# A change to a kernel

A Trainium2 kernel in Tile. Each change is traced through the code before it is run; then its result is given, and at the end why.

## The inputs

From the reference program:

~~~python
D_MODEL = 1024
BATCH = 1
SEQ = 1024
DEPTH = 1
MIX_WIDTH = D_MODEL
CONV_CH = MIX_WIDTH // 2
RWKV_CH = MIX_WIDTH - CONV_CH
RWKV_HEAD = 64
RWKV_HEADS = RWKV_CH // RWKV_HEAD
CONV_WIDTH = 31
LORA_W = 64
LORA_A = 64
LORA_G = 128
RWKV_PROJ = 3 * RWKV_CH + LORA_W + LORA_A + LORA_G
IN_PROJ = 2 * CONV_CH + RWKV_PROJ
RWKV_SPLITS = [RWKV_CH, 2 * RWKV_CH, 3 * RWKV_CH, 3 * RWKV_CH + LORA_W, 3 * RWKV_CH + LORA_W + LORA_A]
PEER_HEADS = 8
PEER_NKEYS = 128
PEER_EXPERTS = PEER_NKEYS * PEER_NKEYS
PEER_DQ = 256
PEER_TOPK = 16
PEER_CHUNK = 128
RMS_EPS = 1e-6
LN_EPS = 1e-5
GN_EPS = 64e-5
kernel_name = 'hymba_conv_rwkv7_peer_adaln_block'
F32 = jnp.float32
_drawn_inputs = setup_inputs
def setup_inputs(seed: int = 0) -> dict:
    key = jax.random.key(seed)
    ks = iter(jax.random.split(key, 32))
    def nrm(shape, scale):
        return scale * jax.random.normal(next(ks), shape, jnp.float32)
    def gain(shape):
        return 1.0 + nrm(shape, 0.02)
    L = DEPTH
    return {
        'x': nrm((BATCH, SEQ, D_MODEL), 1.0),
        'c': nrm((BATCH, D_MODEL), 1.0),
        'ada_w': nrm((L, D_MODEL, 6 * D_MODEL), D_MODEL ** -0.5),
        'ada_b': nrm((L, 6 * D_MODEL), 0.02),
        'norm_mix_g': gain((L, D_MODEL)),
        'w_in': nrm((L, D_MODEL, IN_PROJ), D_MODEL ** -0.5),
        'conv_dw_w': nrm((L, CONV_WIDTH, CONV_CH), CONV_WIDTH ** -0.5),
        'conv_dw_b': nrm((L, CONV_CH), 0.02),
        'conv_ln_w': gain((L, CONV_CH)),
        'conv_ln_b': nrm((L, CONV_CH), 0.02),
        'rwkv_mu': jax.random.uniform(next(ks), (L, RWKV_PROJ), jnp.float32),
        'rwkv_w0': jax.random.uniform(next(ks), (L, RWKV_CH), jnp.float32, -6.0, 1.0),
        'rwkv_w2': nrm((L, LORA_W, RWKV_CH), 0.5 * LORA_W ** -0.5),
        'rwkv_a0': nrm((L, RWKV_CH), 0.1),
        'rwkv_a2': nrm((L, LORA_A, RWKV_CH), 0.5 * LORA_A ** -0.5),
        'rwkv_g2': nrm((L, LORA_G, RWKV_CH), LORA_G ** -0.5),
        'rwkv_k_k': 0.85 + nrm((L, RWKV_CH), 0.02),
        'rwkv_k_a': gain((L, RWKV_CH)),
        'rwkv_r_k': nrm((L, RWKV_HEADS, RWKV_HEAD), 0.1),
        'rwkv_gn_w': gain((L, RWKV_CH)),
        'rwkv_gn_b': nrm((L, RWKV_CH), 0.02),
        'w_out': nrm((L, MIX_WIDTH, D_MODEL), MIX_WIDTH ** -0.5),
        'norm_ffn_g': gain((L, D_MODEL)),
        'peer_w_q': nrm((L, D_MODEL, PEER_HEADS * PEER_DQ), D_MODEL ** -0.5),
        'peer_sub_keys': nrm((L, PEER_HEADS, 2, PEER_NKEYS, PEER_DQ // 2), (PEER_DQ // 2) ** -0.5),
        'peer_u': nrm((L, PEER_EXPERTS, D_MODEL), D_MODEL ** -0.5),
        'peer_v': nrm((L, PEER_EXPERTS, D_MODEL), (PEER_HEADS * PEER_TOPK) ** -0.5),
        'final_g': gain((D_MODEL,)),
    }
def setup_inputs(seed=0):
    import zlib
    import numpy as np
    out = dict(_drawn_inputs(seed))
    spreads = {}
    factors = {'ada_b': 3.018,
     'norm_mix_g': 5.505,
     'conv_dw_b': 64.0,
     'conv_ln_w': 64.0,
     'conv_ln_b': 64.0,
     'rwkv_w2': 18.248,
     'rwkv_a0': 5.381,
     'rwkv_k_k': 24.2,
     'rwkv_k_a': 3.486,
     'rwkv_gn_w': 64.0,
     'rwkv_gn_b': 64.0,
     'norm_ffn_g': 64.0,
     'final_g': 9.455,
     'peer_w_q': 3.251,
     'peer_sub_keys': 3.223,
     'peer_u': 3.934,
     'peer_v': 3.241}
    for name, (base, spread) in spreads.items():
        noise = np.random.default_rng([zlib.crc32(name.encode()), seed]).standard_normal(out[name].shape)
        drawn = base * np.exp(spread * noise) if base else spread * noise
        out[name] = __import__('jax').numpy.asarray(drawn.astype(out[name].dtype))
    for name, factor in factors.items():
        out[name] = (out[name] * factor).astype(out[name].dtype)
    return out
~~~

## The kernel

This version passes the check below. Parts that the changes do not touch are left out, as marked.

~~~python
import math
from contextlib import ExitStack
import concourse.bass as bass
import concourse.tile as tile
from concourse import mybir
from concourse.masks import make_identity
from concourse._compat import with_exitstack
F32 = mybir.dt.float32
F32R = mybir.dt.float32r
I32 = mybir.dt.int32
U32 = mybir.dt.uint32
AF = mybir.ActivationFunctionType
# ... lines 13 to 20 left out
C = 64
NH = 8
TOPK = 16
def _groups():
    out, ends, n = [], [], 0
    for lo, hi in ((0, TOPK // 2), (TOPK // 2, TOPK)):
        for a in range(hi):
            b0, b1 = lo // (a + 1), hi // (a + 1)
            if b0 == b1:
                continue
# ... lines 31 to 47 left out
               ("dw_w", 4 * TAPS), ("ada_b", 48)):
    COLS[_n] = (_o, _w)
    _o += _w
NCOL = _o
MACROS = [128, 128, 256, 256, 256]
GATHER = (0, 2, 6, 7)
GE = 4
RUN_EXPERTS = True
# ... lines 56 to 66 stand in the diff
    __slots__ = ("eng", "fn", "a", "k", "outs", "ins", "dur", "lag", "dma")
    def __init__(self, eng, fn, a, k, outs, ins, dur, lag, dma=0.0):
        self.eng, self.fn, self.a, self.k, self.outs, self.ins = eng, fn, a, k, outs, ins
        self.dur, self.lag, self.dma = dur, lag, dma
class Wait:
    __slots__ = ("cond",)
    def __init__(self, cond):
        self.cond = cond
# ... lines 75 to 81 left out
class Eng:
    def __init__(self, name, eng):
        self._n, self._e = name, eng
    def __getattr__(self, m):
        fn = getattr(self._e, m)
        n = self._n
        def make(*a, **k):
            aps = [x for x in a if _isap(x)] + [x for x in k.values() if _isap(x)]
            out = k.get("out", a[0] if a else None)
            outs = [out.name]
            if n == "PE":
                mov = a[2] if len(a) > 2 else k["in_"]
                cols = _free(mov)
                st = a[1]
                cols = max(cols, _free(st))
                if m == "transpose" or (int(st.shape[0]) <= 64 and _free(st) <= 64):
                    dur = cols * 0.85
                elif mov.dtype == F32:
                    dur = cols * 1.68
                else:
                    dur = max(cols * 0.422, 107)
# ... lines 103 to 122 left out
                if "accum_out" in k or m == "tensor_tensor_reduce":
# ... lines 124 to 137 left out
class Issue:
# ... lines 139 to 145 left out
        self.over = set()
        self.by = {}
        self.bias = {}
        self.ahead = {}
# ... lines 150 to 152 left out
    def tile(self, pool, shape, dt, name, tag, bufs):
        t = pool.tile(shape, dt, name=name, tag=tag, bufs=bufs)
        ring = self.rings.setdefault((id(pool), tag), [])
        if len(ring) >= bufs:
            old = ring.pop(0)
            self.wr[t.name] = self.ac.get(old, 0.0)
            self.by[t.name] = None
        ring.append(t.name)
        return t
# ... lines 162 to 178 left out
        if op.dma and self.cur in self.lead and self.lead[self.cur]():
# ... lines 180 to 190 left out
    def transfer(self, ready, dur):
# ... lines 192 to 195 left out
        for i in range(len(busy)):
            s = max(ready, busy[i][1])
            if i + 1 == len(busy) or s + dur <= busy[i + 1][0]:
                break
# ... lines 200 to 204 left out
    def go(self, streams, until=None):
        until = until or (lambda: all(u in self.over for u in streams))
        heads = self.heads
        while not until():
            best, moved = None, False
            for st in streams:
                if st in self.over:
                    continue
                h = heads.get(st)
                while h is None or (isinstance(h, Wait) and h.cond()):
                    h = next(st, self)
                    moved = True
                    if h is self:
                        self.over.add(st)
                        break
                heads[st] = h
                if h is self or isinstance(h, Wait):
                    continue
                s = self.start(h) + self.bias.get((st, h.eng), 0.0)
                if best is None or s < best[0] - 1e-9:
                    best = (s, st)
            if best is None and moved:
                continue
            if best is None:
                assert until(), "streams wait for each other: " + " ".join(u.__name__ for u in streams if u not in self.over)
                break
            st = self.cur = best[1]
# ... lines 232 to 238 stand in the diff
    V, A, PE, G = Eng("DVE", nc.vector), Eng("ACT", nc.scalar), Eng("PE", nc.tensor), Eng("POOL", nc.gpsimd)
    def LD(out, in_):
        nb = _free(out) * 4 * int(out.shape[0])
        return Op("SP", nc.sync.dma_start, (out, in_), {}, [out.name], [in_.name, out.name], 60, 0, dma=nb / 360.0)
# ... lines 243 to 249 stand in the diff
    psumD = ctx.enter_context(tc.tile_pool(name="psumD", bufs=1, space=PSUM))
    psumC = ctx.enter_context(tc.tile_pool(name="psumC", bufs=1, space=PSUM))
    sel = ctx.enter_context(tc.tile_pool(name="sel", bufs=1))
    first = ExitStack()
    const1 = first.enter_context(tc.tile_pool(name="const1", bufs=1))
    act = first.enter_context(tc.tile_pool(name="act", bufs=1))
    rw = first.enter_context(tc.tile_pool(name="rw", bufs=1))
    gts = first.enter_context(tc.tile_pool(name="gts", bufs=1))
    psum = first.enter_context(tc.tile_pool(name="psum", bufs=1, space=PSUM))
    def tl(pool, shape, name, tag=None, bufs=1, dt=F32):
        return iss.tile(pool, shape, dt, name, tag or name, bufs)
    def pA():
        return tl(psum, [128, 512], "pA", bufs=PSA)
    def pB(shape=(128, 4, 128)):
        return tl(psum, list(shape), "pB", bufs=3)
    def pC():
        return tl(psumC, [128, 512], "pC", bufs=1)
# ... lines 267 to 270 left out
    def dump(name, ap):
        if dbg is not None and name in dbg:
            nc.sync.dma_start(dbg[name], ap)
    NT = sum(MACROS) // 128
    GT_ = [i for i in range(NT) if i in GATHER]
    DT_ = [i for i in range(NT) if i not in GATHER]
    ND = len(DT_)
    NTD = 128 * ND
    WB = 4
    SB = 2
    XB = 3
    CB = {}
    done = DoneDict(xblk=0, taps=0, s=0, sused=0, xs=0, yin=0, ymt=0, conv=0, B=0, ym=0, sel=0, ada=0, fetch=0, used=0, lock=0, G=0)
    def soonest(*ways):
        return min(ways, key=lambda w: iss.free.get(w[-2]._n, 0.0) + w[-1])[0]
# ... lines 286 to 293 left out
    ident = const.tile([128, 128], F32, name="ident")
# ... lines 295 to 304 left out
    vec.tensor_scalar(oneh64, oneh, 1.0 / 64, None, op0=ALU.mult)
    def select(out, src, pattern, base, cm, op, fill=0.0):
        gps.affine_select(out=out, in_=src, pattern=pattern, base=base, channel_multiplier=cm,
# ... lines 308 to 310 left out
    scr = iss.tile(gat, [128, 128], F32, "scr", "row", ROWS)
    scr2 = iss.tile(gat, [128, 128], F32, "scr2", "row", ROWS)
# ... lines 313 to 325 left out
    for half in range(2):
        hs = slice(64 * half, 64 * half + 64)
        select(scr2[:, 0:C], scr[:, 0:C], [[1, C]], 64 * half, -1, ALU.is_gt)
        vec.tensor_copy(gmask[hs, 0, :], scr2[hs, 0:C])
        select(scr2[:, C:2 * C], scr[:, C:2 * C], [[1, C]], 64 * half, -1, ALU.is_ge)
        vec.tensor_copy(gmask[hs, 1, :], scr2[hs, C:2 * C])
    idc = const1.tile([128, C], F32, name="idc")
    vec.tensor_copy(idc[0:64], ident[0:64, 0:64])
    vec.tensor_copy(idc[64:128], ident[64:128, 64:128])
    NLEV = int(math.log2(C))
    lmask = const1.tile([128, NLEV, C], I32, name="lmask")
    pidx = iss.tile(gat, [128, C], I32, "pidx", "row", ROWS)
    sidx = iss.tile(gat, [128, C], I32, "sidx", "row", ROWS)
    m1 = iss.tile(gat, [128, C], I32, "m1", "row", ROWS)
    m2 = iss.tile(gat, [128, C], I32, "m2", "row", ROWS)
    gps.iota(pidx, pattern=[[0, C]], base=0, channel_multiplier=1)
    gps.iota(sidx, pattern=[[1, C]], base=0, channel_multiplier=0)
    vec.tensor_scalar(pidx, pidx, C - 1, None, op0=ALU.bitwise_and)
    for k in range(NLEV):
        vec.tensor_scalar(m1, pidx, k, None, op0=ALU.arith_shift_right)
        vec.tensor_scalar(m2, sidx, k, 1, op0=ALU.arith_shift_right, op1=ALU.bitwise_or)
        vec.tensor_tensor(lmask[:, k, :], m1, m2, op=ALU.is_equal)
        vec.tensor_scalar(m2, sidx, k, None, op0=ALU.arith_shift_right)
        vec.tensor_tensor(m1, m1, m2, op=ALU.not_equal)
        vec.tensor_tensor(lmask[:, k, :], lmask[:, k, :], m1, op=ALU.mult)
# ... lines 351 to 356 left out
    for i, e in enumerate((RMS_EPS, LN_EPS, GN_EPS)):
# ... lines 358 to 360 left out
    vec.tensor_scalar(onemu, cv("mu"), -1.0, 1.0, op0=ALU.mult, op1=ALU.add)
    oneka = const1.tile([128, 4], F32, name="oneka")
    vec.tensor_scalar(oneka, cv("k_a"), -1.0, 1.0, op0=ALU.mult, op1=ALU.add)
# ... lines 364 to 368 left out
    sc_bc = iss.tile(gat, [128, 8, 128], F32, "sc_bc", "u2", 1)
# ... lines 370 to 372 left out
    a_ffn = const.tile([128, 8], F32, name="a_ffn")
    SH1, SC1, GT1, SH2, SC2, GT2 = (modc[:, 8 * i:8 * i + 8] for i in range(6))
# ... lines 375 to 380 left out
    def weights(src, wtag):
        wt = []
# ... lines 383 to 386 left out
    def ada_dve(ns, wtag, ps_of, rowpool):
        for n in ns:
            row = tl(*rowpool)
            for k in range(KB):
                wt = tl(act if wtag == "A" else sel, [128, 512], "wt" + wtag, bufs=WB)
# ... lines 392 to 400 left out
    def ada_chunks(ns, wtag, ps_of, rowpool):
        for n in ns:
            ps = ps_of()
            for k in range(KB):
                wt = tl(act if wtag == "A" else sel, [128, 512], "wt" + wtag, bufs=WB)
                yield LD(wt, ada_w[n, :, k])
                yield PE.matmul(ps, sc_bc[:, k, :], wt, start=k == 0, stop=k == KB - 1)
            row = tl(*rowpool)
# ... lines 409 to 415 left out
        yield A.activation(out, x, AF.Abs_reciprocal_sqrt, bias=epsc[eps] if eps else 0.0)
        yield V.scalar_tensor_tensor(t, x, eps, out, op0=ALU.add, op1=ALU.mult)
        yield V.scalar_tensor_tensor(t, t, -0.5, out, op0=ALU.mult, op1=ALU.mult)
        yield V.scalar_tensor_tensor(out, t, 1.5, out, op0=ALU.add, op1=ALU.mult)
    def mods(x, acol, shcol, n, pool, tag, ps):
        yield from norm(x, n, pool, tag, ps)
        yield from affine(x, acol, shcol)
    def norm(x, n, pool, tag, ps, wide=None):
        if wide is not None:
            yield A.activation(wide, x, AF.Square)
        for k in range(KB):
            if wide is None:
                sq = tl(pool, [128, n], "sq" + tag)
                yield A.activation(sq, x[:, k, :], AF.Square)
            yield PE.matmul(ps[:, :n], onesD, sq if wide is None else wide[:, k, :], start=k == 0, stop=k == KB - 1)
        rs = tl(sel, [128, n], "rsC", tag="qT") if tag == "C" else tl(pool, [128, n], "rs" + tag)
        sq = tl(pool, [128, n], "sq" + tag)
        yield from rsqrt(rs, sq, ps[:, :n], RMS_EPS)
        kn = 1024 // n
        for k in range(0, KB, kn):
            yield V.tensor_tensor(x[:, k:k + kn, :], x[:, k:k + kn, :],
                                  rs.unsqueeze(1).to_broadcast([128, kn, n]), op=ALU.mult)
    def affine(x, acol, shcol):
        for k in range(KB):
            if shcol is not None:
                yield A.activation(x[:, k, :], x[:, k, :], AF.Identity, scale=acol[:, k:k + 1],
                                   bias=shcol[:, k:k + 1])
            else:
                yield A.activation(x[:, k, :], x[:, k, :], AF.Copy, scale=acol[:, k:k + 1])
    xT_v = xT.rearrange("(k p) t -> p k t", p=128)
    outT_v = outT.rearrange("(k p) t -> p k t", p=128)
    XS, YM, YIN, SC, SEL = {}, {}, {}, {}, {}
    def stream_a():
        u = tl(act, [128, 8, 256], "uA")[:, :, :MACROS[0]]
        yield LD(u, xT_v[:, :, 0:MACROS[0]])
        wide = tl(act, [128, 8, 128], "sqw", tag="xs", bufs=XB) if MACROS[0] == 128 else None
# ... lines 452 to 457 left out
        t0 = 0
# ... lines 459 to 461 left out
    def macro_a(t0, n, u):
        nt, i0 = n // 128, t0 // 128
# ... lines 464 to 469 left out
        xs = []
# ... lines 471 to 473 left out
        def proj(b):
            wt = yield from weights(w_in[b], "A")
# ... lines 476 to 503 left out
    def stream_l():
        t0 = 0
# ... lines 506 to 508 left out
    def macro_l(t0, n):
        nt, i0 = n // 128, t0 // 128
# ... lines 511 to 516 left out
        ps = pL()[:, :n]
# ... lines 518 to 520 left out
        yield V.tensor_tensor(cb, cb, rs.unsqueeze(1).to_broadcast([128, 4, n]), op=ALU.subtract)
        ps = pL()[:, :n]
# ... lines 523 to 528 left out
        yield V.tensor_tensor(cb, cb, rs.unsqueeze(1).to_broadcast([128, 4, n]), op=ALU.mult)
# ... lines 530 to 539 left out
        ps = pL()[:, :n]
# ... lines 541 to 547 left out
        yield A.activation(o, ps, AF.Identity, bias=cv("dw_b", c, 1))
# ... lines 549 to 560 left out
    def stream_taps(kind):
        t0 = 0
# ... lines 563 to 580 left out
        return tl(rw, list(shape), name, tag=tag)
# ... lines 582 to 584 left out
    def rwkv_tile(i):
        yield Wait(have(i, 1))
        xs = XS[i]
# ... lines 588 to 594 left out
        yield V.tensor_tensor(z, pz, w0b, op=ALU.add)
# ... lines 596 to 606 left out
        for hh in range(2):
# ... lines 608 to 615 left out
            yield A.activation(pmid[:, s2, :], pc.rearrange("p q a (c t) -> p q a c t", c=2)[:, :, 1, :, 0], AF.Exp,
                               scale=-1.0)
# ... lines 618 to 627 left out
        yield PE.matmul(pn, oneh, t1, start=True, stop=True)
# ... lines 629 to 637 left out
        gs = rt("gs", shape=(128, 128))
        yield A.activation(gs, gl, AF.Sigmoid)
        AR = rt("AR", shape=(128, 4, 2, 128))
        BK = rt("BK", shape=(128, 4, 2, 2, C))
# ... lines 642 to 762 left out
        for c in range(2):
# ... lines 764 to 781 left out
            yield A.copy(y[:, :, ct], py)
            yield V.tensor_tensor(Sc, Sc, psn, op=ALU.add)
            yield V.tensor_tensor(S, Sc, pend[:, :, c:c + 1].to_broadcast([128, 4, 64]), op=ALU.mult)
        pm = pB()
        yield PE.matmul(pm, oneh64, y, start=True, stop=True)
# ... lines 787 to 789 left out
        pv = pB()
        yield PE.matmul(pv, oneh64, sq, start=True, stop=True)
        rs = rt("yrs", "kk")
        yield from rsqrt(rs, sq, pv, GN_EPS)
# ... lines 794 to 797 left out
        for p in range(4):
            yield V.scalar_tensor_tensor(y[:, p, :], y[:, p, :], cv("gn_w", p, 1), bon[:, p, :],
                                         op0=ALU.mult, op1=ALU.add)
        yield Wait(lambda: done["ymt"] > i)
        for p in range(4):
            yield V.scalar_tensor_tensor(YM[i][:, 4 + p, :], y[:, p, :], cv("gn_b", p, 1), pg[:, p, :],
                                         op0=ALU.add, op1=ALU.mult)
    def stream_c():
        yield Wait(lambda: done["yin"])
        yield from ada_dve(range(4, 12), "C", pC, (sel, [128, 512], "adarow", "qT"))
        yield V.scalar_tensor_tensor(a_ffn, SC2, 1.0, cv("g_ffn"), op0=ALU.add, op1=ALU.mult)
        done["ada"] = 1
        t0 = 0
        for n in MACROS:
            yield from macro_c(t0, n)
            t0 += n
    def macro_c(t0, n):
# ... lines 815 to 822 stand in the diff
                for k in range(KB):
                    yield PE.matmul(ps[:, i * 128:(i + 1) * 128], wt(k), YM[i0 + i][:, k, :],
                                    start=k == 0, stop=k == KB - 1)
            yield V.scalar_tensor_tensor(u2[:, b, :], ps, GT1[:, b:b + 1], u2[:, b, :], op0=ALU.mult, op1=ALU.add)
        for i in range(i0, i0 + nt):
            dump("ym%d" % (128 * i), YM[i])
        done["ym"] = i0 + nt
        st = []
        for i in range(nt):
            dump("x1%d" % (t0 + 128 * i), u2[:, :, i * 128:(i + 1) * 128])
            s = dict(x1d=tl(dram, [128, 8, 128], "x1d", bufs=NT))
            if i0 + i in GT_:
# ... lines 835 to 856 stand in the diff
            for j in range(2):
                wt = yield from weights(w_q[2 * h + j], "C")
                ps = pC()[:, :n]
                for k in range(KB):
                    yield PE.matmul(ps, wt(k), u2[:, k, :], start=k == 0, stop=k == KB - 1)
                yield A.copy(qT[:, j, :n], ps)
            for i in range(nt):
                ps = pC()
                for j in range(2):
                    yield PE.matmul(ps[:, j * 128:(j + 1) * 128], qT[:, j, i * 128:(i + 1) * 128], kt[:, j, :],
                                    start=True, stop=True)
                yield Wait(lambda: done["sused"] >= done["s"] - 1)
                s = SC[done["s"]] = tl(sel, [128, 2, 128], "s", bufs=2)
                yield A.copy(s, ps[:, 0:256].rearrange("p (j n) -> p j n", j=2))
                done["s"] += 1
    def stream_d():
        t0 = 0
        for n in MACROS:
            nt, i0 = n // 128, t0 // 128
            t0 += n
            yield Wait(lambda: i0 + nt - 1 in SEL)
            st = [SEL[i0 + i] for i in range(nt)]
            for s in st:
                s.update(sv=tl(sel, [128, NH, 2, TOPK], "sv", bufs=2),
                         si=tl(sel, [128, NH, 2, TOPK], "si", bufs=2, dt=U32))
            hg = HG[min(i0, len(HG) - 1)]
            for h0 in range(0, NH, hg):
                for h in range(h0, h0 + hg):
                    for i in range(nt):
                        k = done["sused"]
                        yield Wait(lambda: done["s"] > k)
                        s = SC.pop(k)
# ... lines 889 to 891 left out
                for i in range(nt):
# ... lines 893 to 902 left out
    def select_experts(st, i, h0, hg):
        hs = slice(h0, h0 + hg)
        sv, si = st["sv"][:, hs], st["si"][:, hs]
        sf = tl(sel, [128, NH, 2, TOPK], "sf", tag="oh", bufs=2)[:, 0:hg]
        yield G.tensor_scalar(sf[:, :, 0, :], si[:, :, 0, :], 128.0, None, op0=ALU.mult)
        yield G.tensor_copy(sf[:, :, 1, :], si[:, :, 1, :])
        cand = tl(sel, [128, NH, NCAND], "cand")
        cidx = tl(sel, [128, NH, NCAND], "cidx")
        for eng, dst, src in ((V, cand, sv), (G, cidx, sf)):
            o = 0
            for a, na, b, nb in GROUPS:
                yield eng.tensor_tensor(dst[:, 0:hg, o:o + na * nb].rearrange("p h (a b) -> p h a b", b=nb),
                                        src[:, :, 0, a:a + na].unsqueeze(3).to_broadcast([128, hg, na, nb]),
                                        src[:, :, 1, b:b + nb].unsqueeze(2).to_broadcast([128, hg, na, nb]),
                                        op=ALU.add)
                o += na * nb
        best = tl(sel, [128, NH, TOPK], "best")
        pos = tl(sel, [128, NH, TOPK], "pos", dt=U32)
        pf = tl(sel, [128, NH, TOPK], "pf")
        ohs = []
        def lookup(h):
            yield G.tensor_copy(pf[:, h, :], pos[:, h, :])
            for q in range(2):
                ks = slice(8 * q, 8 * q + 8)
                nc_ = (NCAND8, NCAND)[q]
                oh = tl(sel, [128, 8, NCAND], "oh", bufs=2)[:, :, 0:nc_]
                yield V.tensor_tensor(oh, pf[:, h, ks].unsqueeze(2).to_broadcast([128, 8, nc_]),
                                      iota[:, 0:nc_].unsqueeze(1).to_broadcast([128, 8, nc_]), op=ALU.is_equal)
                yield G.tensor_tensor(oh, oh, cidx[:, h:h + 1, 0:nc_].to_broadcast([128, 8, nc_]), op=ALU.mult)
                ohs.append((pf[:, h, ks], oh))
        def looked_up():
            while ohs:
                o, oh = ohs.pop(0)
                yield V.tensor_reduce(o, oh, axis=AX.X, op=ALU.add)
        for h in range(hg):
            yield from top16(cand[:, h, :], best[:, h, :], pos[:, h, :], NCAND8, NCAND)
            yield from looked_up()
            yield from lookup(h)
        yield from looked_up()
# ... lines 942 to 948 stand in the diff
        for h in range(0, hg, 2):
            yield G.tensor_copy(st["idx"][(h0 + h) // 2], pf[:, h:h + 2, :])
            st["n"] = 16 * (h0 + h + 2)
        gate = st["gate"][:, hs]
        best = best[:, 0:hg]
        yield V.tensor_tensor(gate, best, best[:, :, 0:1].to_broadcast([128, hg, TOPK]), op=ALU.subtract)
        yield A.activation(gate, gate, AF.Exp)
        gsum = tl(sel, [128, NH, 1], "gsum")[:, 0:hg]
# ... lines 957 to 962 stand in the diff
        dump("gate%d" % (128 * i), st["gate"])
        if i in GT_:
            return
        gate = st["gate"]
        yield Wait(lambda: done["G"] >= DT_.index(i) - SB + 1)
        st["selT"] = tl(gts, [128, 3, 128], "selT", bufs=SB)
        ia = tl(sel, [128, 2, 128], "ia", tag="oh", bufs=2, dt=I32)
        for q in range(4):
            idx = st["idx"][q].rearrange("p h k -> p (h k)")
            qs = slice(32 * q, 32 * q + 32)
            yield V.tensor_scalar(ia[:, 0, qs], idx, 7, None, op0=ALU.arith_shift_right)
            yield V.tensor_scalar(ia[:, 1, qs], idx, 127, None, op0=ALU.bitwise_and)
        fa = tl(sel, [128, 2, 128], "fa", tag="oh", bufs=2)
        yield G.tensor_copy(fa, ia)
        yield lock()
        done["lock"] = 1
        ps = pD()
        for j in range(2):
            yield PE.transpose(ps[:, j * 128:(j + 1) * 128], fa[:, j, :], ident)
        yield PE.transpose(ps[:, 256:384], gate.rearrange("p h k -> p (h k)"), ident)
        yield A.copy(st["selT"], ps[:, 0:384].rearrange("p (j t) -> p j t", j=3))
        done["lock"] = 0
    ONE = []
    none = dict(made=[0, 0], used=[0, 0])
    def stream_g():
        for m, i in enumerate(DT_):
            yield Wait(lambda: done["sel"] > i)
            selT = SEL[i]["selT"]
            for ch in range(8):
                late = int(done["yin"] == NT)
                qs = 4 if late else 2
                for t in range(16 * ch, 16 * ch + 16, qs):
                    yield Wait(lambda: none["used"][late] >= none["made"][late] - 1)
                    none["made"][late] += 1
                    if late:
                        b = tl(act, [128, 4, 128], "oneb2", tag="wtA", bufs=WB)
# ... lines 999 to 1003 left out
                    eb = soonest((G, 580 * qs + 875 * qs * (ea is G)), (A, 445 * qs * GAP),
                                 (V, (195 * qs + 256 * qs * (ea is V)) * GVP))
                    for r in range(qs):
                        yield ea.tensor_scalar(a[:, r, :], iota, selT[:, 0, t + r:t + r + 1],
                                               selT[:, 2, t + r:t + r + 1], op0=ALU.is_equal, op1=ALU.mult)
                        if eb is A:
                            yield A.activation(b[:, r, :], iota, AF.Abs, scale=-1.0, bias=selT[:, 1, t + r:t + r + 1])
# ... lines 1011 to 1013 left out
                    if eb is A:
                        yield A.activation(b, b, AF.Relu, scale=-1.0, bias=1.0)
                    for r in range(qs):
                        ONE.append((a, b, r, late, r == qs - 1))
            done["G"] = m + 1
    def stream_h():
        for m in range(ND):
            for ch in range(8):
# ... lines 1022 to 1026 left out
                for q0 in range(0, 16, 4):
# ... lines 1028 to 1032 left out
                        done["lock"] = 1
                        ps = pD()
                    ps = ps.rearrange("p (q i) -> p q i", q=4)
                    for q in range(4):
                        a, b, r, kind, end = ONE.pop(0)
                        yield PE.matmul(ps[:, q, :], b[:, r, :], a[:, r, :], start=True, stop=True)
                        none["used"][kind] += end
                    yield A.copy(stg[:, :, q0:q0 + 4].rearrange("p i t -> p t i"), ps)
# ... lines 1041 to 1134 stand in the diff
                    yield PE.transpose(pcd[k // 4][:, k % 4 * 128:k % 4 * 128 + 128], acc[:, k, :], ident)
                for k in range(8):
                    yield V.scalar_tensor_tensor(x1[:, k, :], pcd[k // 4][:, k % 4 * 128:k % 4 * 128 + 128],
                                                 GT2[:, k:k + 1], x1[:, k, :], op0=ALU.mult, op1=ALU.add)
                yield A.activation(acc[:, 0:4], x1[:, 0:4], AF.Square)
                yield A.activation(acc[:, 4:8], x1[:, 4:8], AF.Square)
                ps = pC()
                for k in range(8):
                    yield PE.matmul(ps[:, 0:128], onesD, acc[:, k, :], start=k == 0, stop=k == KB - 1)
                rs = tl(gat, [128, 128], "rsD")
                yield from rsqrt(rs, acc[:, 0, :], ps[:, 0:128], RMS_EPS)
                for k in range(8):
                    yield V.scalar_tensor_tensor(x1[:, k, :], x1[:, k, :], cv("g_fin", k, 1), rs,
                                                 op0=ALU.mult, op1=ALU.mult)
                    if k % 4 == 3:
                        yield LD(outT_v[:, k - 3:k + 1, 128 * i:128 * i + 128], x1[:, k - 3:k + 1])
                continue
            for h in range(4):
                x1 = tl(gat, [128, 2, 128], "x1")
                yield LD(x1, SEL[i]["x1d"][:, 2 * h:2 * h + 2, :])
# ... lines 1155 to 1157 left out
                for k in range(2):
                    yield PE.transpose(ps[:, k * 128:(k + 1) * 128], acc[:, 2 * h + k, :], ident)
                for k in range(2):
                    kk = 2 * h + k
                    yield V.scalar_tensor_tensor(acc[:, kk, :], ps[:, k * 128:(k + 1) * 128], GT2[:, kk:kk + 1],
                                                 x1[:, k, :], op0=ALU.mult, op1=ALU.add)
                done["lock"] = 0
            yield from finish(acc, 128 * i, gat)
    Gd = u2T = None
    if ND:
        Gd = tl(dram, [8 * ND, 128, 2048], "Gd")
        u2T = tl(dram, [128, 8, NTD], "u2T")
    by = dict(b=stream_b, d=stream_d, c=stream_c, a=stream_a, l=stream_l, y=stream_y, g=stream_g, h=stream_h)
    st = {k: by[k]() for k in ORDER if RUN_EXPERTS or k not in "gh"}
    iss.ahead = {(st[k], e): v for (k, e), v in AHEAD.items() if k in st}
    iss.chain = {st[k]: v for k, v in dict(a=lambda: not done["yin"], b=lambda: not done["B"], l=lambda: not done["conv"],
                                           c=lambda: done["s"] < MACROS[0] // 16, d=lambda: not done["sel"]).items()}
    iss.lead = {st["a"]: lambda: not done[LEAD]}
    iss.behind = {st["c"]: lambda: not done["ada"]}
    iss.first = {st[k]: k for k in st}
# ... lines 1178 to 1186 stand in the diff
    prefix = [st[k] for k in ORDER[:i] if k in st] + taps + [st[k] for k in ORDER[i:] if k in st]
    if not ND or not RUN_EXPERTS:
        iss.go(prefix + experts)
        first.close()
        return
    early = [st[k] for k in "abylgh"] + taps
    iss.go(prefix + experts, until=lambda: all(u in iss.over for u in early) and done["ym"] == NT)
    claim["over"] = 1
    first.close()
    dn = ctx.enter_context(tc.tile_pool(name="dn", bufs=1))
    psum2 = ctx.enter_context(tc.tile_pool(name="psum2", bufs=1, space=PSUM))
    NE = 128
    NO = NE // GE * 8
    d = dict(W=0, V=0, H=0, P=0, M=0, C=0, O=0, S=0)
    W_, V_, C_, PH, PO, GT = {}, {}, {}, {}, {}, {}
    accT = tl(dn, [128, 8, NTD], "accT")
    uh = tl(dn, [128, 8, NTD], "uh2", dt=F32R)
    ul = tl(dn, [128, 8, NTD], "ul2", dt=F32R)
    def stream_du():
        for k in range(KB):
            yield LD(accT[:, k, :], u2T[:, k, :])
            yield A.copy(uh[:, k, :], accT[:, k, :])
            yield V.tensor_tensor(ul[:, k, :], accT[:, k, :], uh[:, k, :], op=ALU.subtract)
        d["U"] = 1
        for e in range(NE):
            w = tl(dn, [128, 8, 128], "w", bufs=2)
            yield LD(w, peer_uT[e])
            yield Wait(lambda: d["H"] >= e - 1)
            wh = tl(dn, [128, 8, 128], "wh", bufs=2, dt=F32R)
            wl = tl(dn, [128, 8, 128], "wl", bufs=2, dt=F32R)
            yield A.copy(wh, w)
            yield G.tensor_tensor(wl, w, wh, op=ALU.subtract)
# ... lines 1219 to 1225 stand in the diff
            yield Wait(lambda: d["O"] >= n - 1)
            vh = tl(dn, [128, GE, 128], "vh", bufs=2, dt=F32R)
            vl = tl(dn, [128, GE, 128], "vl", bufs=2, dt=F32R)
            yield A.copy(vh, v)
            yield G.tensor_tensor(vl, v, vh, op=ALU.subtract)
            V_[n] = (vh, vl)
            d["V"] = n + 1
    def stream_mm():
        for n in range(NE + 1):
            if n < NE:
                yield Wait(lambda: d["W"] > n and d["P"] >= n - 1)
                wh, wl = W_.pop(n)
                PH[n] = ps = tl(psum2, [128, 512], "ph", bufs=2)[:, :NTD]
                m = 0
                for a, b in ((wh, uh), (wl, uh), (wh, ul)):
# ... lines 1241 to 1244 left out
            if n % GE == 0 and n:
                yield Wait(lambda: d["C"] >= n)
                for o in range(8 * (n // GE - 1), 8 * (n // GE)):
                    yield Wait(lambda: d["V"] > o and d["S"] >= o - 3)
                    vh, vl = V_.pop(o)
                    PO[o] = ps = tl(psum2, [128, 512], "po", bufs=4)[:, :NTD]
                    m = 0
                    for j in range(GE):
                        ch, cl = C_[n - GE + j]
                        for a, b in ((vh, ch), (vl, ch), (vh, cl)):
                            yield PE.matmul(ps, a[:, j, :], b, start=m == 0, stop=m == 3 * GE - 1)
                            m += 1
                    d["O"] = o + 1
    def stream_dg():
        hc = 4 * ND
        for m in range(NE // 4 + 1):
            half = 1 - m % 2
# ... lines 1262 to 1264 left out
            src = Gd[half * hc:half * hc + hc, :, e0 * 16:e1 * 16].rearrange("c p a -> p c a")
# ... lines 1266 to 1287 left out
    def stream_sum():
        x1, ps, sq = None, None, None
# ... lines 1290 to 1295 left out
        for n in range(NO):
            kk = n % 8
            if n == NO - 8:
                yield Wait(lambda: d["W"] == NE)
                x1 = [tl(dn, [128, 2, NTD], "x1f", tag=("w", "wh")[q // 2], bufs=2) for q in range(4)]
                for q in range(4):
                    for m, i in enumerate(DT_):
                        yield LD(x1[q][:, :, m * 128:m * 128 + 128], SEL[i]["x1d"][:, 2 * q:2 * q + 2, :])
            yield Wait(lambda: d["O"] > n)
            if n < 8:
                yield V.tensor_copy(accT[:, kk, :], PO.pop(n))
            elif n < NO - 8:
                yield V.tensor_tensor(accT[:, kk, :], accT[:, kk, :], PO.pop(n), op=ALU.add)
            else:
                xk = x1[kk // 2][:, kk % 2, :]
                yield V.tensor_tensor(accT[:, kk, :], accT[:, kk, :], PO.pop(n), op=ALU.add)
                yield V.scalar_tensor_tensor(xk, accT[:, kk, :], GT2[:, kk:kk + 1], xk, op0=ALU.mult, op1=ALU.add)
# ... lines 1313 to 1319 left out
        yield from rsqrt(rs, accT[:, 0, :], ps, RMS_EPS)
        for kk in range(8):
            xk = x1[kk // 2][:, kk % 2, :]
            if kk % 8 in (2, 5):
                yield A.activation(xk, xk, AF.Copy, scale=cv("g_fin", kk, 1))
                yield G.tensor_tensor(xk, xk, rs, op=ALU.mult)
            else:
                yield V.scalar_tensor_tensor(xk, xk, cv("g_fin", kk, 1), rs, op0=ALU.mult, op1=ALU.mult)
# ... lines 1328 to 1334 stand in the diff
    def colv(a, n):
        return a.reshape(n, 128).T
    order = [8 + i for i in range(14)]
    for i in range(4):
        order += [i, 4 + i]
    def blocks(w):
        return w.reshape(8, 128, -1, 128).transpose(2, 1, 0, 3)
    dww = f["conv_dw_w"][0].T.reshape(4, 128, TAPS).transpose(1, 0, 2).reshape(128, 4 * TAPS)
# ... lines 1343 to 1350 left out
    d = {
        "xT": f["x"][0].T,
        "cols": np.concatenate([parts[n] for n in COLS], axis=1),
        "ada_w": f["ada_w"][0].reshape(8, 128, 12, 512).transpose(2, 1, 0, 3),
        "w_in": blocks(f["w_in"][0])[order],
        "w0": f["rwkv_w0"],
        "w2a2": np.concatenate([f["rwkv_w2"][0], f["rwkv_a2"][0]], axis=0),
        "g2": f["rwkv_g2"][0],
# ... lines 1359 to 1366 stand in the diff
def kernel(**inputs):
    import numpy as _np
    import concourse.bacc as _bacc
    from concourse.bass_utils import run_bass_kernel_spmd as _run
    nc = _bacc.Bacc("TRN2", target_bir_lowering=False, num_devices=1)
    arrays, args = {}, []
    for name, a in layout(inputs).items():
# ... lines 1374 to 1376 left out
    with tile.TileContext(nc, schedule_with_timeline_sim=True) as tc:
        block_kernel(tc, *args)
    r = _run(nc, [arrays], core_ids=[0])
    return _np.ascontiguousarray(r.results[0]["out_0_dram"].T)[None]
~~~

## The check

Each version is built for the chip and then run in the instruction-level simulator with its race detector on. The run must end, and the outputs must be finite and agree with the reference within bounds. A version can fail by a data race, a semaphore race, a deadlock, NaN or inf, wrong values, a read of memory that it has not written, or a refusal by the build. The simulator fills memory that was never written with NaN and refuses most reads of bytes that still belong to an earlier tile. Tile gives a tile its slot at its first write; tiles of one tag take their slots in the order in which the code first writes them, while other ready work may be reordered; a deadlock over slots is found when the kernel is built. The race detector takes semaphore waits and drains, with what follows from them, as order. Queue order serves between TensorE's matmuls and transposes, except in the row-tile case below; on another engine it does not order a compute instruction's write after an earlier compute instruction's read, whatever the distance. It also counts as data races, when nothing orders them, two engines on one PSUM bank and 32-partition quadrant, reads included; two matmuls from different row tiles of one tiling mode into one bank and quadrant; and two Pool instructions in which different Q7 cores both read or both write the same 16 partitions, the cores being counted from each operand's start partition. A wait on an engine's compute instruction covers its earlier compute instructions. Most reads of SBUF or PSUM bytes last written under another tensor's name are refused, padding included.

## Change 1, to the kernel above

~~~diff
--- before.py
+++ after.py
@@ -56,11 +56,12 @@
 BIAS = {("use", "DVE"): 1500.0, ("useg", "POOL"): 0.0, ("a", "PE"): 0.0}
 DoneDict = dict
 ORDER = "blaghdcy"
-ROWS, PSA, CONV = 4, 2, "vvgg"
+ROWS, PSA, CONV = 3, 2, "vvgg"
 HG = (2, 8)
 AHEAD = {("fetch", None): 1000, ("b", None): 300, ("d", None): 300}
 FIRST = dict(a=3000, b=2000, l=1500, c=500, d=1000)
 LEAD = "xs"
+HU = 2
 USEG = 1000.0
 GVP, GAP = 1.5, 1.0
 class Op:
@@ -232,7 +233,7 @@
             self.run(heads[st])
             heads[st] = None
 @with_exitstack
-def block_kernel(ctx, tc, xT, cols, ada_w, w_in, w0, w2a2, g2, w_out, w_q, keysT, peer_u, peer_v, peer_uT, outT, dbg=None):
+def block_kernel(ctx, tc, xT, cols, ada_w, w_in, w0, w2a2, g2, w_out, w_q, keysT, peer_uv, peer_uT, outT, dbg=None):
     nc = tc.nc
     iss = Issue()
     iss.tc = tc
@@ -243,7 +244,7 @@
     def GA(out, src, idx):
         return Op("POOL", nc.gpsimd.indirect_dma_start, (),
                   dict(out=out, out_offset=None, in_=src, in_offset=bass.IndirectOffsetOnAxis(ap=idx, axis=0)),
-                  [out.name], [idx.name, out.name], 1050, 0, dma=1460.0)
+                  [out.name], [idx.name, out.name], 1050, 0, dma=2920.0)
     const = ctx.enter_context(tc.tile_pool(name="const", bufs=1))
     gat = ctx.enter_context(tc.tile_pool(name="gat", bufs=1))
     dram = ctx.enter_context(tc.tile_pool(name="dram", bufs=1, space=DRAM))
@@ -815,8 +816,22 @@
         nt, i0 = n // 128, t0 // 128
         u2 = tl(sel, [128, 8, 256], "uC")[:, :, :n]
         yield LD(u2, xT_v[:, :, t0:t0 + n])
-        yield Wait(lambda: done["B"] >= i0 + nt and done["conv"] >= i0 + nt)
-        for b in range(8):
+        yield Wait(lambda: done["conv"] >= i0 + nt)
+        if not t0:
+            for half in range(2):
+                if half:
+                    yield Wait(lambda: done["B"] >= i0 + nt)
+                for b in range(8):
+                    wt = tl(sel, [128, 4, 128], "wtC", bufs=WB)
+                    yield LD(wt, w_out[b][:, 4 * half:4 * half + 4])
+                    ps = pC()[:, :n]
+                    for i in range(nt):
+                        for k in range(4):
+                            yield PE.matmul(ps[:, i * 128:(i + 1) * 128], wt[:, k, :], YM[i0 + i][:, 4 * half + k, :],
+                                            start=k == 0, stop=k == 3)
+                    yield V.scalar_tensor_tensor(u2[:, b, :], ps, GT1[:, b:b + 1], u2[:, b, :], op0=ALU.mult, op1=ALU.add)
+        yield Wait(lambda: done["B"] >= i0 + nt)
+        for b in range(8) if t0 else ():
             wt = yield from weights(w_out[b], "C")
             ps = pC()[:, :n]
             for i in range(nt):
@@ -835,22 +850,26 @@
                 s["u2d"] = tl(dram, [128, 1024], "u2d", bufs=NT)
             yield LD(s["x1d"], u2[:, :, i * 128:(i + 1) * 128])
             st.append(s)
-        yield from mods(u2, a_ffn, SH2, n, sel, "C", pC())
-        for i in range(nt):
-            if i0 + i in DT_:
-                m = DT_.index(i0 + i) * 128
-                yield LD(u2T[:, :, m:m + 128], u2[:, :, i * 128:(i + 1) * 128])
-                continue
-            for h in range(2):
-                ps = pC()
-                for k in range(4):
-                    yield PE.transpose(ps[:, k * 128:(k + 1) * 128], u2[:, h * 4 + k, i * 128:(i + 1) * 128], ident)
-                uh = tl(sel, [128, 512], "uh", tag="qT")
-                yield A.copy(uh, ps)
-                yield LD(st[i]["u2d"][:, h * 512:(h + 1) * 512], uh)
+        wide = tl(gat, [128, 2, 8, 128], "sqw2", tag="row", bufs=ROWS)[:, 0] if not t0 and n == 128 else None
+        yield from norm(u2, n, sel, "C", pC(), wide)
+        yield from affine(u2, a_ffn, SH2)
         for i in range(nt):
             SEL[i0 + i] = st[i]
         for h in range(NH):
+            if h == HU:
+                for i in range(nt):
+                    if i0 + i in DT_:
+                        m = DT_.index(i0 + i) * 128
+                        yield LD(u2T[:, :, m:m + 128], u2[:, :, i * 128:(i + 1) * 128])
+                        continue
+                    for q in range(2):
+                        ps = pC()
+                        for k in range(4):
+                            yield PE.transpose(ps[:, k * 128:(k + 1) * 128], u2[:, q * 4 + k, i * 128:(i + 1) * 128], ident)
+                        uh = tl(sel, [128, 512], "uh", tag="qT")
+                        yield A.copy(uh, ps)
+                        yield LD(st[i]["u2d"][:, q * 512:(q + 1) * 512], uh)
+                    st[i]["put"] = 1
             kt = tl(sel, [128, 2, 128], "kt")
             yield LD(kt, keysT[h])
             qT = tl(sel, [128, 2, 256], "qT")
@@ -942,7 +961,7 @@
         pool, nb = (gat, 3) if i in GT_ else (sel, 1)
         if not h0:
             if i in GT_ and RUN_EXPERTS:
-                yield Wait(lambda: done["used"] >= 256 * (GT_.index(i) - 2))
+                yield Wait(lambda: done["used"] >= 128 * (GT_.index(i) - 2))
             st["gate"] = tl(pool, [128, NH, TOPK], "gate", bufs=nb)
             st["idx"] = [tl(pool, [128, 2, TOPK], "idx%d" % q, bufs=nb, dt=I32) for q in range(4)]
             st["n"] = 0
@@ -957,6 +976,7 @@
         yield V.tensor_reduce(gsum, gate, axis=AX.X, op=ALU.add)
         yield V.reciprocal(gsum, gsum)
         yield V.tensor_tensor(gate, gate, gsum.to_broadcast([128, hg, TOPK]), op=ALU.mult)
+        st["gates"] = 16 * (h0 + hg)
     def selected(st, i):
         for q in range(4):
             dump("idx%d_%d" % (128 * i, q), st["idx"][q])
@@ -1041,94 +1061,73 @@
                     if not late:
                         done["lock"] = 0
                 yield LD(Gd[m * 8 + ch], stg.rearrange("p i t -> p (i t)"))
-    ROW, USED = {}, set()
-    claim = dict(n=0, end=0, left=0, over=0)
+    ROW, DOT, USED, U2 = {}, {}, set(), {}
+    claim = dict(n=0, over=0)
     def stream_fetch():
         for m, i in enumerate(GT_):
-            for half, src in enumerate((peer_u, peer_v)):
-                for j in range(128):
-                    n = (2 * m + half) * 128 + j
-                    yield Wait(lambda: (n < ROWS or n - ROWS in USED) and i in SEL and SEL[i].get("n", 0) > j)
-                    ROW[n] = tl(gat, [128, 1024], "row", bufs=ROWS)
-                    yield GA(ROW[n], src, SEL[i]["idx"][j // 32][:, j // 16 % 2, j % 16:j % 16 + 1])
-                    done["fetch"] = n + 1
+            for j in range(128):
+                n = m * 128 + j
+                yield Wait(lambda: (n < ROWS or n - ROWS in USED) and i in SEL and SEL[i].get("n", 0) > j)
+                ROW[n] = tl(gat, [128, 2048], "row", bufs=ROWS)
+                yield GA(ROW[n], peer_uv, SEL[i]["idx"][j // 32][:, j // 16 % 2, j % 16:j % 16 + 1])
+                done["fetch"] = n + 1
     def finish(x1, t0, pool):
         yield lock()
         done["lock"] = 1
         yield from mods(x1, cv("g_fin"), None, 128, pool, "D", pD())
         done["lock"] = 0
         yield LD(outT_v[:, :, t0:t0 + 128], x1)
-    def rows_dve(do):
-        while claim["n"] < claim["end"]:
-            yield Wait(lambda: done["fetch"] > claim["n"] or claim["n"] == claim["end"])
-            if claim["n"] == claim["end"]:
-                break
-            n = claim["n"]
-            claim["n"] += 1
-            yield from do(n % 128, ROW.pop(n))
-            USED.add(n)
-            claim["left"] -= 1
-        yield Wait(lambda: not claim["left"])
-        done["used"] = claim["end"]
+    def stream_use():
+        for m, i in enumerate(GT_):
+            yield Wait(lambda: done["fetch"] > m * 128 and SEL[i].get("put") and claim["n"] >= m * 128)
+            u2 = tl(gat, [128, 1024], "u2")
+            yield LD(u2, SEL[i]["u2d"])
+            U2[m] = u2
+            while claim["n"] < (m + 1) * 128:
+                yield Wait(lambda: done["fetch"] > claim["n"] or claim["n"] == (m + 1) * 128)
+                if claim["n"] == (m + 1) * 128:
+                    break
+                n = claim["n"]
+                claim["n"] += 1
+                hj = tl(gat, [128, 1], "hj", bufs=2 * ROWS)
+                row = ROW[n][:, 0:1024]
+                yield V.tensor_tensor_reduce(row, row, u2, 1.0, 0.0, ALU.mult, ALU.add, hj)
+                DOT[n] = hj
     def stream_useg():
         while True:
-            yield Wait(lambda: claim["over"] or (claim["n"] < claim["end"] and done["fetch"] > claim["n"]
+            yield Wait(lambda: claim["over"] or (claim["n"] // 128 in U2 and done["fetch"] > claim["n"]
                                                  and iss.free["POOL"] + USEG < iss.free["DVE"]))
             if claim["over"]:
                 return
             n = claim["n"]
             claim["n"] += 1
-            row = ROW.pop(n)
-            j = n % 128
-            if n // 128 % 2 == 0:
-                yield G.tensor_tensor(row, row, claim["u2"], op=ALU.mult)
-                yield A.activation(row, row, AF.Copy, accum_out=claim["hg"][:, j:j + 1])
-                claim["hn"] += 1
-            else:
-                scale = claim["hh"][:, j:j + 1]
-                if not claim["an"]:
-                    claim["an"] = 1
-                    yield A.activation(claim["accg"], row, AF.Copy, scale=scale)
+            hj = tl(gat, [128, 1], "hj", bufs=2 * ROWS)
+            row = ROW[n][:, 0:1024]
+            yield G.tensor_tensor(row, row, U2[n // 128], op=ALU.mult)
+            yield A.activation(row, row, AF.Copy, accum_out=hj)
+            DOT[n] = hj
+    def stream_add():
+        for m, i in enumerate(GT_):
+            acc = None
+            for j in range(128):
+                n = m * 128 + j
+                yield Wait(lambda: n in DOT and SEL[i].get("gates", 0) > j)
+                if acc is None:
+                    acc = tl(gat, [128, 8, 128], "acc")
+                    accf = acc.rearrange("p k t -> p (k t)")
+                    gate = SEL[i]["gate"].rearrange("p h k -> p (h k)")
+                hj = DOT.pop(n)
+                row = ROW.pop(n)[:, 1024:2048]
+                yield A.activation(hj, hj, AF.Gelu)
+                yield V.tensor_tensor(hj, hj, gate[:, j:j + 1], op=ALU.mult)
+                if j:
+                    yield V.scalar_tensor_tensor(accf, row, hj, accf, op0=ALU.mult, op1=ALU.add)
                 else:
-                    yield A.activation(row, row, AF.Copy, scale=scale)
-                    yield G.tensor_tensor(claim["accg"], claim["accg"], row, op=ALU.add)
-            USED.add(n)
-            claim["left"] -= 1
-    def stream_use():
-        for m, i in enumerate(GT_):
-            yield Wait(lambda: done["fetch"] > 2 * m * 128)
-            u2 = tl(gat, [128, 1024], "u2")
-            yield LD(u2, SEL[i]["u2d"])
-            hh = tl(gat, [128, 128], "hh")
-            hg = tl(gat, [128, 128], "hg")
-            yield V.memset(hh, 0.0)
-            yield V.memset(hg, 0.0)
-            claim.update(end=(2 * m + 1) * 128, left=128, u2=u2, hg=hg, hn=0)
-            def dot(j, row):
-                yield V.tensor_tensor_reduce(row, row, u2, 1.0, 0.0, ALU.mult, ALU.add, hh[:, j:j + 1])
-            yield from rows_dve(dot)
-            if claim["hn"]:
-                yield V.tensor_tensor(hh, hh, hg, op=ALU.add)
-            yield A.activation(hh, hh, AF.Gelu)
-            yield Wait(lambda: done["sel"] > i)
-            yield V.tensor_mul(hh, hh, SEL[i]["gate"].rearrange("p h k -> p (h k)"))
-            acc = tl(gat, [128, 8, 128], "acc")
-            accf = acc.rearrange("p k t -> p (k t)")
-            claim.update(end=(2 * m + 2) * 128, left=128, hh=hh, an=0)
-            if not claim["over"]:
-                claim["accg"] = tl(gat, [128, 1024], "accg")
-            new = [True]
-            def add(j, row):
-                if new[0]:
-                    yield V.tensor_scalar(accf, row, hh[:, j:j + 1], None, op0=ALU.mult)
-                else:
-                    yield V.scalar_tensor_tensor(accf, row, hh[:, j:j + 1], accf, op0=ALU.mult, op1=ALU.add)
-                new[0] = False
-            yield from rows_dve(add)
-            if claim["an"]:
-                yield V.tensor_tensor(accf, accf, claim["accg"], op=ALU.add)
+                    yield V.tensor_scalar(accf, row, hj, None, op0=ALU.mult)
+                USED.add(n)
+                done["used"] = n + 1
             if m == len(GT_) - 1 and claim["over"]:
-                x1 = tl(gat, [128, 8, 128], "x1l", tag="row", bufs=ROWS)
+                x1 = tl(gat, [128, 2, 8, 128], "x1l", tag="row", bufs=ROWS)[:, 0]
                 yield LD(x1, SEL[i]["x1d"])
                 pcd = [pC(), pD()]
                 for k in range(8):
@@ -1178,9 +1177,9 @@
     iss.bias = {(st[k], e): v for (k, e), v in BIAS.items() if k in st}
     experts = []
     if RUN_EXPERTS:
-        experts = [stream_fetch(), stream_use(), stream_useg()]
-        iss.ahead.update({(e, k[1]): v for k, v in AHEAD.items() for e, n in zip(experts, ("fetch", "use", "useg")) if n == k[0]})
-        iss.bias.update({(experts[1], "DVE"): BIAS["use", "DVE"], (experts[2], "POOL"): BIAS["useg", "POOL"]})
+        experts = [stream_fetch(), stream_add(), stream_use(), stream_useg()]
+        iss.ahead.update({(e, k[1]): v for k, v in AHEAD.items() for e, n in zip(experts, ("fetch", "add", "use", "useg")) if n == k[0]})
+        iss.bias.update({(experts[1], "DVE"): BIAS["use", "DVE"], (experts[2], "DVE"): BIAS["use", "DVE"], (experts[3], "POOL"): BIAS["useg", "POOL"]})
     taps = [stream_taps(k) for k in "pgv" if k in CONV]
     iss.ahead.update({(t, k[1]): v for k, v in AHEAD.items() for t in taps if k[0] == "taps"})
     i = ORDER.index("l")
@@ -1219,7 +1218,7 @@
             W_[e] = (wh, wl)
             d["W"] = e + 1
     def stream_dv():
-        pv = peer_v.rearrange("(g j e) (q f) -> g q e j f", j=GE, e=128, q=8)
+        pv = peer_uv[:, 1024:2048].rearrange("(g j e) (q f) -> g q e j f", j=GE, e=128, q=8)
         for n in range(NO):
             v = tl(dn, [128, GE, 128], "v", bufs=3)
             yield LD(v, pv[n // 8, n % 8])
@@ -1328,7 +1327,7 @@
             for m, t, w in runs:
                 yield LD(outT_v[:, kk, t:t + w], xk[:, m:m + w])
     iss.go(experts + [st["d"], st["c"], stream_mm(), stream_post(), stream_sum(), stream_dg(), stream_du(), stream_dv()])
-_ARGS = ["xT", "cols", "ada_w", "w_in", "w0", "w2a2", "g2", "w_out", "w_q", "keysT", "peer_u", "peer_v", "peer_uT"]
+_ARGS = ["xT", "cols", "ada_w", "w_in", "w0", "w2a2", "g2", "w_out", "w_q", "keysT", "peer_uv", "peer_uT"]
 def layout(inputs):
     import numpy as np
     f = {k: np.asarray(v) for k, v in inputs.items()}
@@ -1359,8 +1358,7 @@
         "w_out": blocks(f["w_out"][0]),
         "w_q": blocks(f["peer_w_q"][0]),
         "keysT": f["peer_sub_keys"][0].transpose(0, 3, 1, 2),
-        "peer_u": f["peer_u"][0],
-        "peer_v": f["peer_v"][0],
+        "peer_uv": np.concatenate([f["peer_u"][0], f["peer_v"][0]], axis=1),
         "peer_uT": f["peer_u"][0].reshape(128, 128, 8, 128).transpose(0, 3, 2, 1),
     }
     return {k: np.ascontiguousarray(d[k]) for k in _ARGS}
~~~

### Trace

1. Hunks in diff order.
- Constants: `ROWS` 4 to 3, so tag "row" in `gat` has three slots. `HU = 2` is added.
- Signature: `peer_uv` replaces `peer_u` and `peer_v`. `GA` changes only its modelled DMA time.
- `macro_c`: for `t0 == 0`, w_out is applied in two halves of four k-blocks (tag "wtC", PSUM pC). A `wide` tile "sqw2" takes tag "row". The u2d/u2T stores move to `h == HU`, with flag "put".
- Selection: the `used` threshold goes from 256 to 128 per tile, and `gates` is added.
- Experts: rows become [128, 2048], `hj` tiles (bufs 6) replace `hh`/`hg`/`accg`, and `stream_add` is new. `x1l` is a "row" tile of the new size.
- Stream lists, `stream_dv`'s source, `_ARGS` and `layout` follow.

2. Which users of tag "row" depend on the count 4? The setup lines allocate `scr`, `scr2`, then `pidx`, `sidx`, `m1`, `m2`, each as `iss.tile(gat, ..., "row", ROWS)`. All pass through `pool.tile(..., tag=tag, bufs=bufs)`, now with bufs=3. `iss.tile`'s `ring.pop(0)` only updates the cost model and frees nothing. A slot returns when the last accessor of its tile is done. How many of these six are live together?
- `scr` and `scr2` are last seen in the `for half` loop (the mask selects, copied to `gmask`), before `pidx` is written. They can drain and free their slots.
- `gps.iota(pidx, ...)` is the first write of `pidx`: slot one.
- `gps.iota(sidx, ...)` is the first write of `sidx`: slot two.
- In trip k=0, `vec.tensor_scalar(m1, pidx, 0, ...)` first-writes `m1`: slot three.
- Next, `vec.tensor_scalar(m2, sidx, 0, 1, ...)` first-writes `m2` and needs a fourth slot.

3. Can any of the three be released before `m2`'s first write? `NLEV = log2(64) = 6`, so k runs 0 to 5.
- `pidx` is read at every k by `tensor_scalar(m1, pidx, k, ...)`, last at k=5.
- `sidx` is read twice per trip, last at k=5; the very instruction waiting for the slot also reads it.
- `m1` is read at k=0 by `tensor_tensor(lmask[:, 0, :], m1, m2, is_equal)`, which needs `m2`, and it is used up to k=5.

So no slot is free.

4. Could reordering let the later `pidx` reads go first? At k=1, the write of `m1` overwrites bytes that k=0's `tensor_tensor(lmask[:, 0, :], m1, m2, ...)` and `tensor_tensor(m1, m1, m2, ...)` read, so it follows them; those follow the first write of `m2`. The k=5 read of `pidx` sits behind that chain through k=1..4. Releasing `pidx` therefore needs `m2`, and `m2` needs a release of `pidx`, `sidx` or `m1`. `sidx`'s later reads write `m2` itself, so they cannot run earlier either. The cycle holds in every order.

With `ROWS = 4` the four tiles filled exactly four slots, which is why the version before passes. With three, one is short.

5. Do left-out lines matter here? Lines 313-325 may use further setup tiles, but extra "row" users cannot add a slot. The allocations of `pidx`, `sidx`, `m1`, `m2` and the whole loop are printed and the diff does not touch them. The cycle stands on printed lines.

6. Space: "row" goes from 4 x 4096 = 16384 to 3 x 8192 = 24576 bytes per partition, +8192. `accg` (4096), `hh` and `hg` (512 each) go; `hj` adds six small slots, 192 bytes at 32 bytes each. The net is about +3264. The total cannot be formed from the printed lines, so a refusal for space stays only possible.

7. First-half w_out: `YM[..][:, 4 * half + k, :]` for half 0 reads the conv channels after `done["conv"]`; half 1 waits for `done["B"]`. Each half's `ps` starts at k==0 and stops at k==3, and both sums are added into `u2` through `scalar_tensor_tensor`; the weight halves match `w_out[b][:, 4 * half:4 * half + 4]`. The arithmetic agrees with the full sum. One accumulation group per column range runs to completion before the next starts, so clearing `has_written` over the bank harms none: the Trainium skill's PSUM page says only bits, not data, are cleared.

8. `hj` life: fetch of row n waits for `n - ROWS in USED`, so at most three rows are unfinished and six `hj` slots suffice. `DOT[n] = hj` is set after the reducing instruction is issued, and `stream_add` waits on `n in DOT` and on `gates > j`, so the gate columns read at j are written. The threshold `128 * (GT_.index(i) - 2)` matches the new 128 rows per tile.

9. u2d: `stream_use` waits for `put`, set after both half stores, so its `LD(u2, ...)` reads written DRAM. `peer_uv[:, 1024:2048]` holds v, as `concatenate([u, v], axis=1)` builds it, and the gather takes full 2048-wide rows. Nothing wrong turns up here.

10. Weighing: the slot cycle of steps 2 to 4 is certain on every schedule and lies in the setup, before any expert row is fetched. Space is merely possible. The forecast is that scheduling the kernel finds a deadlock over "row" at `m2`'s first write.

Verdict before the run: it deadlocks (chance of passing: 3 in 100).

### Result

The version deadlocked.

~~~text
DeadlockException: Deadlock detected!
Tile m2_140 (needed by I-145, InstTensorScalarPtr from kernel.py::347) is waiting for a slot of tag 'row' of pool 'gat' (bufs=3); all of that tag's slots are held by m1_139, pidx_137, sidx_138.
Tile kt_5253 (needed by I-5254, InstDMACopy from kernel.py::179) is waiting for a slot of tag 'kt' (without tag= or offset=, a tile's tag is its name) of pool 'sel' (bufs=1); all of that tag's slots are held by kt_4709.
Tile uC_7434 (needed by I-7435, InstDMACopy from kernel.py::179) is waiting for a slot of tag 'uC' (without tag= or offset=, a tile's tag is its name) of pool 'sel' (bufs=1); all of that tag's slots are held by uC_3296.
Tile AZ_1118 (needed by I-1207, InstActivation from kernel.py::179) is waiting for a slot of tag 'BK' of pool 'rw' (bufs=1); all of that tag's slots are held by BK_716.
Tile gs_2200 (needed by I-2208, InstActivation from kernel.py::179) is waiting for a slot of tag 'gs' (without tag= or offset=, a tile's tag is its name) of pool 'rw' (bufs=1); all of that tag's slots are held by gs_701.
Tile uA_4406 (needed by I-4407, InstDMACopy from kernel.py::179) is waiting for a slot of tag 'uA' (without tag= or offset=, a tile's tag is its name) of pool 'act' (bufs=1); all of that tag's slots are held by uA_2612.
Tile pb_3362 (needed by I-3363, InstTensorCopy from kernel.py::179) is waiting for a slot of tag 'pb' (without tag= or offset=, a tile's tag is its name) of pool 'act' (bufs=2); all of that tag's slots are held by pb_3174, pb_3234.
Tile wtC_3730 (needed by I-3731, InstDMACopy from kernel.py::179) is waiting for a slot of tag 'wtC' (without tag= or offset=, a tile's tag is its name) of pool 'sel' (bufs=4); all of that tag's slots are held by wtC_3614, wtC_3643, wtC_3672, wtC_3701.
[cut]
~~~

## Trying a fix

Steps 2 to 4 found this fault: `m2_140` waits at kernel.py::347 for a slot of tag 'row' (bufs=3), all held by `m1_139`, `pidx_137` and `sidx_138`. The repair packs `m1` and `m2` into one slot, keeping `ROWS` at 3.

~~~diff
--- before.py
+++ after.py
@@ -338,6 +338,6 @@
     pidx = iss.tile(gat, [128, C], I32, "pidx", "row", ROWS)
     sidx = iss.tile(gat, [128, C], I32, "sidx", "row", ROWS)
-    m1 = iss.tile(gat, [128, C], I32, "m1", "row", ROWS)
-    m2 = iss.tile(gat, [128, C], I32, "m2", "row", ROWS)
+    m12 = iss.tile(gat, [128, 2, C], I32, "m12", "row", ROWS)
+    m1, m2 = m12[:, 0, :], m12[:, 1, :]
     gps.iota(pidx, pattern=[[0, C]], base=0, channel_multiplier=1)
     gps.iota(sidx, pattern=[[1, C]], base=0, channel_multiplier=0)
~~~

The mask loop now holds three "row" tiles, `pidx`, `sidx` and `m12`, so no write in it needs a fourth slot. The two halves of `m12` are disjoint, 512 bytes per partition in all, inside a slot of 8192, so no space is added. The larger rows still raise the `gat` total by about 3264 bytes against an unprinted budget, and the expert streams have not yet run. A pass is more likely than not. Chance of passing: 72 in 100.

The patched version passed the check.

The run confirms that packing `m1` and `m2` lets the build finish with `ROWS` at 3, and that the larger rows fit. The patched version was not run on a chip, and no run tested the other hunks alone. The patch cures the fault for the check and gives up no part of the change: the two halves now share one release, but their last uses stand side by side. Packing `pidx` with `sidx` would free a slot too.

## Why change 1 failed

The deciding rule is that a slot returns only after all accesses of its tile, and that first writes within a tag keep the order of the code. The second half is stated under the check; the first is Tile's release of a tile, which depends on all its accessors. Before the change `ROWS` 4 gave the four mask tiles of the setup exactly one slot each, with none to spare. The other waiting tiles listed are likely downstream of this one.

On a chip. The build stops while the instructions are being ordered, so no program exists and nothing reaches a chip.

The trace in hindsight. The forecast was right. Steps 2 to 4 decided it, and they hold: four live tiles, three slots, and no release possible in any order.

Step 6's growth recounts: 24576 - 16384 = 8192, less 4096 + 1024, plus 192, gives 3264. Its space doubt is settled by the patched version, which fits with the same "row" size. Steps 7 to 9 found nothing wrong, though the lines that set `done["conv"]` and `done["B"]` are not printed; the pass in the simulator agrees. Step 5 allowed for left-out lines 313 to 325 without resting on them.

To carry over. When a change lowers a `bufs` constant shared by a tag, list every user of that tag, unchanged setup code included, and count how many of its tiles are live at once against the new number.
